# A change to a kernel

A Trainium2 kernel in Tile. Each change is traced through the code before it is run; then its result is given, and at the end why.

## The inputs

From the reference program:

~~~python
D_MODEL = 1024
BATCH = 1
SEQ = 1024
DEPTH = 1
N_HEADS = 16
HEAD_DIM = D_MODEL // N_HEADS
D_ATTN = N_HEADS * HEAD_DIM
BLOCK_Q = 128
SB_SCALE = HEAD_DIM ** -0.5
POOL_WINDOWS = (2, 4, 8, 16)
N_POOL_GROUPS = len(POOL_WINDOWS)
D_POOL = D_MODEL
POOL_GROUP_DIM = D_POOL // N_POOL_GROUPS
SPLITS = (D_ATTN, D_ATTN, D_ATTN, D_ATTN, D_POOL, D_POOL, D_MODEL, D_MODEL)
IN_COLS = sum(SPLITS)
EPS = 1e-6
kernel_name = "hybrid_stickbreak_pool_block"
_drawn_inputs = setup_inputs
def setup_inputs(seed: int = 0) -> dict:
    key = jax.random.key(seed)
    ks = jax.random.split(key, 13)
    f32 = jnp.float32
    nrm = lambda k, shape, s: jax.random.normal(k, shape, f32) * s
    return {
        "x": nrm(ks[0], (BATCH, SEQ, D_MODEL), 1.0),
        "c": nrm(ks[1], (BATCH, D_MODEL), 1.0),
        "norm_gain": 1.0 + nrm(ks[2], (DEPTH, D_MODEL), 0.05),
        "w_ada": nrm(ks[3], (DEPTH, D_MODEL, 3 * D_MODEL), 0.5 * D_MODEL ** -0.5),
        "b_ada": nrm(ks[4], (DEPTH, 3 * D_MODEL), 0.01),
        "w_in": nrm(ks[5], (DEPTH, D_MODEL, IN_COLS), D_MODEL ** -0.5),
        "pool_w": nrm(ks[6], (DEPTH, N_POOL_GROUPS, POOL_GROUP_DIM, POOL_GROUP_DIM), POOL_GROUP_DIM ** -0.5),
        "pool_scale": 1.0 + nrm(ks[7], (DEPTH, D_POOL), 0.1),
        "w_branch_a": nrm(ks[8], (DEPTH, D_ATTN, D_MODEL), D_ATTN ** -0.5),
        "w_branch_b": nrm(ks[9], (DEPTH, D_POOL, D_MODEL), D_POOL ** -0.5),
        "w_out": nrm(ks[10], (DEPTH, D_MODEL, D_MODEL), D_MODEL ** -0.5),
        "final_gain": 1.0 + nrm(ks[11], (D_MODEL,), 0.05),
    }
def setup_inputs(seed=0):
    import zlib
    import numpy as np
    out = dict(_drawn_inputs(seed))
    spreads = {}
    factors = {'norm_gain': 5.294, 'b_ada': 8.0, 'pool_scale': 5.329}
    for name, (base, spread) in spreads.items():
        noise = np.random.default_rng([zlib.crc32(name.encode()), seed]).standard_normal(out[name].shape)
        drawn = base * np.exp(spread * noise) if base else spread * noise
        out[name] = __import__('jax').numpy.asarray(drawn.astype(out[name].dtype))
    for name, factor in factors.items():
        out[name] = (out[name] * factor).astype(out[name].dtype)
    return out
~~~

## The kernel

This version passes the check below.

~~~python
from contextlib import ExitStack
from itertools import cycle
import concourse.bass as bass
import concourse.tile as tile
from concourse import mybir
from concourse._compat import with_exitstack
from concourse.masks import make_identity
F32 = mybir.dt.float32
F32R = mybir.dt.float32r
AF = mybir.ActivationFunctionType
ALU = mybir.AluOpType
PSUM = bass.MemoryType.PSUM
P = 128
D = 1024
S = 1024
KB = D // P
NP = 8
QUANTA = (70,) * 8
GATES = (0, 1, 2, 1, 2, 1, 1, 2)
HT_ORDER = ((0, 0), (0, 2), (1, 0), (1, 2), (0, 1), (0, 3), (1, 1), (1, 3))
LEAD = {0: 3, 1: 3, 2: 3, 3: 3}
NBE = (4, 4)
SHARE = (7,) * 8
DEPTH = 2
FIRST = (32, 30)
Z_TAGS = ("z",)
BANKS = {"pj": 2, "z": 2, "av": 2, "tr": 2}
NWT = 4
PLAIN = 8
LO_V = (1, 1, 1, 1, 1, 1, 1, 0)
LO_PB = (1, 1, 1, 1, 1, 1, 2, 2)
DIFFS = {1: 0, 4: 1, 7: 2, 10: 3}
HD = 64
LOAD_WO = (0, 0, 0, 1, 1, 2, 2, 2)
WHOLE, G2 = 2, 1
BUSY = 2
EPS = 1e-6
WINDOWS = (2, 4, 8, 16)
CQ, CK, CV, CZA, CU, CZB, CMA, CMB = (8 * i for i in range(8))
@with_exitstack
def block_kernel(ctx, tc, a, out):
    nc = tc.nc
    v, act, gp = nc.vector, nc.scalar, nc.gpsimd
    def pool(name, **kw):
        return tc.tile_pool(name=name, bufs=1, reuse_waits="tile", **kw)
    const = ctx.enter_context(pool("const"))
    big = ctx.enter_context(pool("big"))
    wts = ctx.enter_context(pool("wts"))
    dram = ctx.enter_context(tc.tile_pool(name="dram", bufs=1, space=bass.MemoryType.DRAM))
    psp = ctx.enter_context(tc.tile_pool(name="psp", bufs=2, space=PSUM))
    def bank(tag, name):
        return psp.tile([P, 512], F32, tag=tag, bufs=BANKS[tag], name=name)
    ga_d = dram.tile([NP, P, S], F32, name="ga_d")
    sa_d = dram.tile([KB, P, S], F32, name="sa_d")
    g_d = dram.tile([1, D], F32, name="g_d")
    v_d = dram.tile([NP, P, 8, 4 * HD], F32, name="v_d")
    sb_d = dram.tile([KB, P, S], F32, name="sb_d")
    pb_d = dram.tile([KB, P, S], F32, name="pb_d")
    u_d = dram.tile([KB, P, S], F32, name="u_d")
    wl_d = dram.tile([5 * KB, P, D], F32, name="wl_d")
    ident = const.tile([P, P], F32, name="ident")
    make_identity(nc, ident)
    ones = const.tile([P, P], F32, name="ones")
    gp.memset(ones, 1.0)
    mhalf = const.tile([P, 8], F32, name="mhalf")
    gp.memset(mhalf, -0.5)
    vecs = const.tile([P, 40], F32, name="vecs")
    nc.sync.dma_start(vecs, a["vecs"])
    c_v, gain_v, psc_v = vecs[:, 0:8], vecs[:, 8:16], vecs[:, 16:24]
    bada_v = vecs[:, 24:40]
    pinned = [False]
    def order(op):
        def issue(*args, **kw):
            ins = op(*args, **kw)
            if pinned[0]:
                tc.keep_in_program_order(ins)
        return issue
    mm = order(nc.tensor.matmul)
    def transpose(dst, src):
        order(nc.tensor.transpose)(dst, src, ident)
    def split(src, shape, pl, tag, bufs, hi_eng, lo_eng, name):
        hl = pl.tile([shape[0], 2] + list(shape[1:]), F32R, tag=tag, bufs=bufs, name=name)
        hi, lo = hl[:, 0], hl[:, 1]
        copy_to(hi_eng, hi, src)
        lo_eng.tensor_tensor(lo, src, hi.bitcast(F32), op=ALU.subtract)
        return hi, lo
    def copy_to(eng, dst, src):
        if eng is act:
            act.copy(dst, src)
        elif eng is gp:
            gp.tensor_scalar(dst, src, 1.0, 0.0, op0=ALU.mult, op1=ALU.add)
        else:
            v.tensor_copy(dst, src)
    def load_w(src, name, hi_eng, lo_eng):
        raw = wts.tile([P, KB, P], F32, tag="raw", bufs=2, name=name + "_raw")
        nc.sync.dma_start(raw.rearrange("p k c -> p (k c)"), src)
        return split(raw, [P, KB, P], wts, "whl", 2, hi_eng, lo_eng, name)
    tiles = []
    gates = [c + j for j in range(KB) for c in (CMA, CMB)]
    for p in range(NP):
        tiles += [CK + p, CQ + p] + [gates.pop(0) for _ in range(GATES[p])] + [CZA + p]
    tiles += gates
    early_lo = iter(range(PLAIN, len(tiles)))
    def make_lo(pl, n, tag=None):
        for _ in range(n):
            i = next(early_lo)
            if tag:
                raw, hi = (pl.tile([P, D], t_, tag=tag, bufs=5, name=f"l{i}_{n_}") for n_, t_ in (("raw", F32), ("hi", F32R)))
            else:
                raw = pl.tile([P, D], F32, tag="lraw", bufs=3, name=f"l{i}_raw")
                hi = pl.tile([P, D], F32R, tag="lhi", bufs=1, name=f"l{i}_hi")
            nc.sync.dma_start(raw, a["w_in"][tiles[i]])
            act.copy(hi, raw)
            v.tensor_sub(raw.bitcast(F32R), raw, hi.bitcast(F32))
            nc.sync.dma_start(wl_d[i], raw)
    def load_parts(i, name):
        if i < PLAIN:
            return load_w(a["w_in"][tiles[i]], name, act, gp)
        raw = wts.tile([P, KB, P], F32, tag="raw", bufs=2, name=name + "_raw")
        nc.sync.dma_start(raw.rearrange("p k c -> p (k c)"), a["w_in"][tiles[i]])
        hl = wts.tile([P, 2, KB, P], F32R, tag="whl", bufs=2, name=name)
        nc.sync.dma_start(hl[:, 1].rearrange("p k c -> p (k c)").bitcast(F32), wl_d[i])
        act.copy(hl[:, 0], raw)
        return hl[:, 0], hl[:, 1]
    def mm3(ps, whl, mhl, kbs, mov, first=True, last=True):
        (wh, wl), (mh, ml) = whl, mhl
        n = len(kbs)
        for i, kb in enumerate(kbs):
            for j, (w, m) in enumerate(((wh, mh), (wh, ml), (wl, mh))):
                mm(
                    ps, w[:, kb], mov(m, kb),
                    start=first and i == 0 and j == 0, stop=last and i == n - 1 and j == 2,
                )
    hT = big.tile([P, 2, KB, S], F32R, tag="hm", bufs=1, name="hT")
    h_hi, h_lo = hT[:, 0], hT[:, 1]
    def hmov(sh):
        return lambda m, kb: m[:, kb, sh * 512:sh * 512 + 512]
    def project(ct, name, use, he, le):
        whl = load_w(a["w_in"][ct], name, he, le)
        for sh in range(2):
            ps = bank("pj", f"{name}_{sh}")
            mm3(ps, whl, (h_hi, h_lo), range(KB), hmov(sh))
            use(sh, ps)
    def sigmoid_out(pl, bufs, dst, name):
        def use(sh, ps):
            sg = pl.tile([P, 512], F32, tag="sg", bufs=bufs, name=f"{name}_sg{sh}")
            tc.keep_in_program_order(act.activation(sg, ps, AF.Sigmoid))
            act.dma_start(dst[:, sh * 512:sh * 512 + 512], sg)
        return use
    def copy_out(pl, bufs, dst, name):
        def use(sh, ps):
            sg = pl.tile([P, 512], F32, tag="sg", bufs=bufs, name=f"{name}_sg{sh}")
            act.copy(sg, ps)
            act.dma_start(dst[:, sh * 512:sh * 512 + 512], sg)
        return use
    early = ExitStack()
    first = early.enter_context(pool("first", side="right"))
    with pool("init") as init:
        sig = const.tile([P, 8], F32, name="csig")
        act.activation(sig, c_v, AF.Sigmoid)
        sc = const.tile([P, 8], F32, name="csilu")
        v.tensor_mul(sc, c_v, sig)
        affb = const.tile([P, 8], F32, name="affb")
        v.scalar_tensor_tensor(affb, bada_v[:, 8:16], 1.0, gain_v, ALU.add, ALU.mult)
        crow = init.tile([P, D], F32, tag="vjunk", bufs=1, name="crow")[0:1]
        nc.sync.dma_start(crow, a["c_row"])
        scb = init.tile([P, D], F32, name="scb")
        idle = bank("av", "idle")
        for _ in range(BUSY):
            mm(idle[:, :P], ones, ident, start=True, stop=True)
        crows = [bank("tr", f"crow{hf}") for hf in range(2)]
        for hf in range(2):
            mm(crows[hf], ones[0:1, :], crow[:, hf * 512:hf * 512 + 512], start=True, stop=True)
        def spread():
            for hf in range(2):
                sigb = init.tile([P, 512], F32, tag="hf", bufs=2, name=f"sigb{hf}")
                order(act.activation)(sigb, crows[hf], AF.Sigmoid)
                order(v.tensor_mul)(scb[:, hf * 512:hf * 512 + 512], crows[hf], sigb)
        mods = init.tile([P, KB, 2], F32, name="mods")
        mod = [mods[:, kb] for kb in range(KB)]
        xe = [init.tile([P, D + 1], F32, name=f"x{sb}") for sb in range(4)]
        for x_ in xe:
            gp.memset(x_[:, D:], (EPS * D) ** 0.5)
        xs = [x_[:, :D] for x_ in xe]
        def load(dst, src):
            tc.keep_in_program_order(nc.sync.dma_start(dst, src))
        def load_x(sb):
            if sb in (4, 6):
                pr = init.tile([P, 2, D], F32, tag="wa", bufs=3, name=f"x{sb}")
                xs.extend([pr[:, 0], pr[:, 1]])
            load(xs[sb], a["x"][sb * P:(sb + 1) * P, :])
        stats = {}
        def square_x(sb):
            st = stats[sb] = init.tile([P, 4], F32, tag="st", bufs=4, name=f"st{sb}")
            junk = init.tile([P, D + 1], F32, tag="junk", bufs=1, name=f"junk{sb}")[:, :D + (sb < 4)]
            order(act.activation)(junk, xs[sb] if sb > 3 else xe[sb], AF.Square, scale=D ** -0.5, accum_out=st[:, 0:1])
            if sb > 3:
                gp.tensor_scalar(st[:, 0:1], st[:, 0:1], 1.0, EPS, op0=ALU.mult, op1=ALU.add)
            gp.tensor_tensor(st[:, 2:3], st[:, 0:1], mhalf[:, 0:1], op=ALU.pow)
        def scale_x(sb, cl=slice(0, D)):
            order(v.tensor_scalar_mul)(xs[sb][:, cl], xs[sb][:, cl], stats[sb][:, 2:3])
        was = {}
        def load_mod(kb, parts=(slice(0, 2),)):
            if kb not in was:
                was[kb] = init.tile([P, 2, D], F32, tag="wa", bufs=3, name=f"wa{kb}")
            for i in parts:
                load(was[kb][:, i].rearrange("p k c -> p (k c)"), a["w_mod"][kb][:, i.start * D:i.stop * D])
        accs_m = {}
        def modulation(kb, parts_=(0, 1)):
            wa = was[kb]
            if kb not in accs_m:
                accs_m[kb] = init.tile([P, 2], F32, tag="acc", bufs=2, name=f"acc{kb}")
            acc = accs_m[kb]
            for i in parts_:
                vj = init.tile([P, D], F32, tag="vjunk", bufs=1, name=f"mj{kb}_{i}")
                order(v.scalar_tensor_tensor)(vj, wa[:, i], 1.0, scb, ALU.mult, ALU.mult, accum_out=acc[:, i:i + 1])
                if kb == 0 and i == 0:
                    order(v.tensor_add)(mod[0][:, 0:1], acc[:, 0:1], bada_v[:, 0:1])
                elif kb == 0:
                    order(v.scalar_tensor_tensor)(mod[0][:, 1:2], acc[:, 1:2], gain_v[:, 0:1], affb[:, 0:1], ALU.mult, ALU.add)
                elif i == 0:
                    order(act.activation)(mod[kb][:, 0:1], acc[:, 0:1], AF.Identity, bias=bada_v[:, kb:kb + 1])
                else:
                    order(act.activation)(mod[kb][:, 1:2], acc[:, 1:2], AF.Identity, bias=affb[:, kb:kb + 1], scale=gain_v[:, kb:kb + 1])
            if parts_[-1] == 1:
                del was[kb]
        xts = {}
        def turn_x(sh, kb):
            pt = xts[sh, kb] = bank(("tr", "av")[kb % 2], f"xt{sh}_{kb}")
            for i in range(4):
                transpose(pt[:, i * P:(i + 1) * P], xs[4 * sh + i][:, kb * P:(kb + 1) * P])
        def make_h(sh, kb, lo_eng):
            hf = init.tile([P, 512], F32, tag="hf", bufs=2, name=f"hf{sh}_{kb}")
            order(act.activation)(hf, xts.pop((sh, kb)), AF.Identity, bias=mod[kb][:, 0:1], scale=mod[kb][:, 1:2])
            sl = slice(sh * 512, sh * 512 + 512)
            order(act.copy)(h_hi[:, kb, sl], hf)
            lows[kb] = hf
            if lo_eng:
                low_h(sh, kb, lo_eng)
        lows = {}
        def low_h(sh, kb, lo_eng):
            hf, sl = lows.pop(kb), slice(sh * 512, sh * 512 + 512)
            order(lo_eng.tensor_sub)(h_lo[:, kb, sl], hf, h_hi[:, kb, sl].bitcast(F32))
        NA = 6
        tags = ("pj", "pj", "z", "z", "av", "tr")
        wg, maps, halves = {}, {}, {}
        def load_map(g):
            maps[g] = init.tile([P, 2, 256], F32, tag="praw", bufs=2, name=f"praw{g}")
            load(maps[g], a["pool_w"][g].rearrange("(k p) d -> p k d", p=P))
        def load_half(g, hf, raw=None):
            if raw is None:
                raw = wts.tile([P, D], F32, tag="raw", bufs=2, name=f"wt{g}_{hf}_raw")
            load(raw, a["w_ut"][g, hf])
            halves[g, hf] = raw.rearrange("p (c k) -> p c k", c=2)
        def split_map(g):
            hl = init.tile([P, 2, 2, 256], F32R, tag="phl", bufs=1, name=f"phl{g}")
            order(act.copy)(hl[:, 0], maps[g])
            order(v.tensor_sub)(hl[:, 1], maps[g], hl[:, 0].bitcast(F32))
            maps[g] = hl
        def split_half(g, hf):
            raw = halves[g, hf]
            hl = halves[g, hf] = wts.tile([P, 2, 2, 512], F32R, tag="whl", bufs=2, name=f"wt{g}_{hf}")
            order(act.copy)(hl[:, 0], raw)
            order(v.tensor_sub)(hl[:, 1], raw, hl[:, 0].bitcast(F32))
        def mapped(g, q, tag):
            if g not in wg:
                wg[g] = first.tile([P, 2, KB, 256], F32R, tag="wg", bufs=4, name=f"wg{g}")
            ps = bank(tag, f"wm{g}_{q}")
            th, ml = halves[g, q // 2], maps[g]
            for e in range(2):
                ks = slice((2 * q + e) % 4 * P, (2 * q + e) % 4 * P + P)
                pairs = [(th[:, cb, ks], ml[:, cb]) for cb in range(2)] if g < WHOLE else [
                    (th[:, i, cb, ks], ml[:, j, cb]) for i, j in ((0, 0), (0, 1), (1, 0)) for cb in range(2)]
                for n, (l, r) in enumerate(pairs):
                    mm(ps[:, e * 256:e * 256 + 256], l, r, start=n == 0, stop=n == len(pairs) - 1)
            def out(which=(0, 1)):
                dst = wg[g][:, :, 2 * q:2 * q + 2].rearrange("p i k d -> p i (k d)")
                if 0 in which:
                    order(act.copy)(dst[:, 0], ps)
                if 1 in which:
                    order(v.tensor_sub)(dst[:, 1], ps, dst[:, 0].bitcast(F32))
            return out
        def parts(i):
            sl = slice(i % 2 * P, i % 2 * P + P)
            return wg[i // 2][:, 0, :, sl], wg[i // 2][:, 1, :, sl]
        use = [copy_out(first, 2, u_d[i], f"u{i}") for i in range(KB)]
        load_half(0, 0)
        load_map(0)
        load_half(0, 1)
        load_x(0)
        load_map(1)
        t1 = wts.tile([P, 2, KB * P], F32, tag="whl", bufs=2, name="wt1")
        load_half(1, 0, t1[:, 0])
        load_x(1)
        load_mod(0, [slice(0, 1)])
        load_x(2)
        load_mod(0, [slice(1, 2)])
        load_x(3)
        load_half(1, 1, t1[:, 1])
        load_mod(1)
        load_mod(2)
        pinned[0] = True
        hi, lo_ = (0,), (1,)
        spread()
        m00 = mapped(0, 0, "pj")
        square_x(0)
        m00(hi)
        m00(lo_)
        m01 = mapped(0, 1, "pj")
        m01(hi)
        scale_x(0)
        m01(lo_)
        m02 = mapped(0, 2, "z")
        square_x(1)
        m02()
        scale_x(1)
        m03 = mapped(0, 3, "z")
        modulation(0, (0,))
        m03()
        square_x(2)
        m10 = mapped(1, 0, "pj")
        m10(hi)
        m11 = mapped(1, 1, "pj")
        modulation(0, (1,))
        load_mod(3)
        load_map(2)
        for hf in range(2):
            load_half(2, hf)
        square_x(3)
        scale_x(2, slice(0, P))
        m10(lo_)
        m11(hi)
        scale_x(3, slice(0, P))
        m11(lo_)
        m12 = mapped(1, 2, "z")
        turn_x(0, 0)
        scale_x(2, slice(P, D))
        scale_x(3, slice(P, D))
        make_h(0, 0, None)
        m13 = mapped(1, 3, "z")
        turn_x(0, 1)
        m12(hi)
        modulation(1)
        load_mod(4)
        low_h(0, 0, v)
        m12(lo_)
        m13(hi)
        m13(lo_)
        make_h(0, 1, None)
        whl = {i: parts(i) for i in range(4)}
        accs = [bank(tags[i], f"ua{i}") for i in range(4)]
        h = (h_hi, h_lo)
        sl = slice(0, 512)
        for kb in range(KB):
            new = kb == G2 + 3
            if new:
                for i in (4, 5):
                    whl[i] = parts(i)
                    accs.append(bank(tags[i], f"ua{i}"))
            todo = [(i, k) for i in range(len(accs)) for k in range(0 if i > 3 and new else kb, kb + 1)]
            for n, (i, k) in enumerate(todo):
                mm(accs[i], whl[i][0][:, k], h_hi[:, k, sl], start=k == 0, stop=False)
                mm(accs[i], whl[i][1][:, k], h_hi[:, k, sl], start=False, stop=False)
            if kb + 2 < KB:
                turn_x(0, kb + 2)
                modulation(kb + 2)
                if kb + 5 < KB:
                    load_mod(kb + 5)
            if kb + 1 < KB:
                low_h(0, kb + 1, v)
            for i, k in todo:
                mm(accs[i], whl[i][0][:, k], h_lo[:, k, sl], start=False, stop=k == KB - 1)
            if kb + 2 < KB:
                make_h(0, kb + 2, None)
            if kb == G2:
                split_map(2)
                for hf in range(2):
                    split_half(2, hf)
            if kb in (G2 + 1, G2 + 2):
                for q in (0, 1):
                    mapped(2, 2 * (kb - G2 - 1) + q, ("av", "tr")[q])()
            if kb == 3:
                load_map(3)
                for hf in range(2):
                    load_half(3, hf)
            if kb == KB - 2:
                for sb in range(4, 8):
                    load_x(sb)
                split_map(3)
                for hf in range(2):
                    split_half(3, hf)
                for sb in range(4, 8):
                    square_x(sb)
                    scale_x(sb)
        for q in range(4):
            mapped(3, q, ("av", "tr")[q % 2])()
        for i in (6, 7):
            whl[i] = parts(i)
        pinned[0] = False
        for i in range(NA):
            use[i](0, accs[i])
        for i in range(NA, KB):
            ps = bank("pj", f"u{i}_0")
            mm3(ps, whl[i], h, range(KB), hmov(0))
            use[i](0, ps)
        for kb in range(KB):
            turn_x(1, kb)
            make_h(1, kb, v)
    invn = const.tile([P, 16], F32, name="invn")
    for j in range(16):
        gp.memset(invn[:, j:j + 1], 1.0 / (16 - j))
    dhls = {}
    def make_d(j):
        win = WINDOWS[j // 2]
        u = dif.tile([P, S + 16], F32, tag="u", bufs=2, name=f"u{j}")
        v.memset(u[:, S:], 0.0)
        nc.sync.dma_start(u[:, :S], u_d[j])
        cur, n, step = u, S + 16, 1
        while step < win:
            nxt = dif.tile([P, S + 16], F32, tag="win", bufs=2, name=f"win{j}_{step}")
            n -= step
            v.tensor_add(nxt[:, :n], cur[:, :n], cur[:, step:step + n])
            cur, step = nxt, 2 * step
        t0 = S - win + 1
        d = dif.tile([P, S], F32, tag="d", bufs=5, name=f"d{j}")
        v.scalar_tensor_tensor(d[:, :t0], cur[:, :t0], 1.0 / win, u[:, :t0], ALU.mult, ALU.subtract)
        tl = dif.tile([P, 16], F32, tag="tl", bufs=2, name=f"tl{j}")
        v.tensor_mul(tl[:, :win - 1], cur[:, t0:S], invn[:, 16 - win + 1:])
        v.tensor_sub(d[:, t0:], tl[:, :win - 1], u[:, t0:S])
        dhls[j] = d
    with pool("vp") as vp:
        def load_wv(hf, k2):
            raw = wts.tile([P, 2, 512], F32, tag="raw", bufs=2, name=f"wv{hf}_{k2}_raw")
            nc.sync.dma_start(raw.rearrange("p k c -> p (k c)"), a["w_v"][hf, k2])
            return split(raw, [P, 2, 512], vp, "wv", 6, act, v, f"wv{hf}_{k2}")
        wv = [[load_wv(0, k2) for k2 in range(4)]]
        for i in reversed(range(KB)):
            ps = bank("pj", f"u{i}_1")
            mm3(ps, whl[i], h, range(KB), hmov(1))
            use[i](1, ps)
            make_lo(vp, 1)
        early.close()
        diffs = ExitStack()
        dif = diffs.enter_context(pool("dif", side="right"))
        for hf in range(2):
            if hf == 0:
                wv.append([load_wv(1, k2) for k2 in range(4)])
            for sb in range(8):
                ss = slice(sb * P, (sb + 1) * P)
                ps = bank("pj", f"v{sb}_{hf}")
                for kb in range(KB):
                    hh, hl = h_hi[:, kb, ss], h_lo[:, kb, ss]
                    wh, wl = (w[:, kb % 2] for w in wv[hf][kb // 2])
                    for n, (l, w) in enumerate(((hh, wh), (hh, wl), (hl, wh))):
                        mm(ps, l, w, start=kb == 0 and n == 0, stop=kb == KB - 1 and n == 2)
                vo = dif.tile([P, 8, 2, HD], F32R, tag="vo", bufs=3, name=f"vo{sb}_{hf}")
                pv = ps.rearrange("p (h d) -> p h d", d=HD)
                act.copy(vo[:, :, 0], pv)
                v.tensor_sub(vo[:, :, 1], pv, vo[:, :, 0].bitcast(F32))
                nc.sync.dma_start(
                    v_d[4 * hf:4 * hf + 4, :, sb].rearrange("n p c -> p n c"),
                    vo.rearrange("p (n h) i d -> p n (h i d)", h=2).bitcast(F32),
                )
                make_lo(vp, LO_V[sb])
                if 8 * hf + sb in DIFFS:
                    make_d(DIFFS[8 * hf + sb])
    with pool("pb") as pb:
        gb = pb.tile([P, 2, KB, S], F32R, name="gb")
        for j in range(KB):
            if j not in dhls:
                make_d(j)
            zs = [pb.tile([P, 512], F32, tag="zs", bufs=3, name=f"zs{j}_{sh}") for sh in range(2)]
            def silu(sh, ps):
                z, sl = zs[sh], slice(sh * 512, sh * 512 + 512)
                act.activation(z, ps, AF.Sigmoid)
                v.tensor_mul(z, ps, z)
                v.scalar_tensor_tensor(z, dhls[j][:, sl], psc_v[:, j:j + 1], z, ALU.mult, ALU.mult)
                act.copy(gb[:, 0, j, sl], z)
                v.tensor_sub(gb[:, 1, j, sl], z, gb[:, 0, j, sl].bitcast(F32))
            project(CZB + j, f"wzb{j}", silu, act, v)
            del dhls[j]
        gacc, bg = (dif.tile([P, S + 16], F32, tag="u", bufs=2, name=n)[:, :D] for n in ("gacc", "bg"))
        nc.sync.dma_start(bg, a["b_gate"].broadcast_to([P, D]))
        for j in range(KB):
            sm = [pb.tile([P, 512], F32, tag="zs", bufs=3, name=f"sm{j}_{sh}") for sh in range(2)]
            whl = load_w(a["w_branch_b"][j], f"wb{j}", v, gp)
            wg = wts.tile([P, D], F32, tag="raw", bufs=2, name=f"wg{j}")
            nc.sync.dma_start(wg, a["w_gate"][j * P:(j + 1) * P, :])
            if j == 0:
                v.tensor_scalar_mul(gacc, wg, sc[:, 0:1])
            else:
                v.scalar_tensor_tensor(gacc, wg, sc[:, j:j + 1], gacc, ALU.mult, ALU.add)
            for sh in range(2):
                ps = bank("pj", f"pb{j}_{sh}")
                mm3(ps, whl, (gb[:, 0], gb[:, 1]), range(KB), hmov(sh))
                act.copy(sm[sh], ps)
                nc.sync.dma_start(pb_d[j][:, sh * 512:sh * 512 + 512], sm[sh])
            make_lo(dif, LO_PB[j], "d")
        for hf in range(2):
            sl = slice(hf * 512, hf * 512 + 512)
            ps = bank("z", f"gate{hf}")
            mm(ps, ones, gacc[:, sl], start=True, stop=True)
            v.tensor_add(bg[:, sl], ps, bg[:, sl])
        nc.sync.dma_start(g_d, bg[0:1, :])
    diffs.close()
    logits = ExitStack()
    atz = logits.enter_context(pool("atz", side="right"))
    with pool("at") as at:
        pair = {}
        klz = [atz.tile([P, 2, S], F32R, name=f"kl{i}") for i in range(2)]
        for t_ in klz:
            for h in range(2):
                gp.memset(t_[64 * (1 - h):64 * (1 - h) + 64, h].bitcast(F32), 0.0)
        def pair_tiles(p, use):
            def tile_(tag, shape, dt=F32R, pl=atz):
                return pl.tile([P] + shape, dt, tag=tag, bufs=2, name=f"{tag}_{p}")
            if use is use_k:
                pair[p] = dict(kh=tile_("kh", [2, S]), kl=klz[p % 2])
            elif use is use_q:
                pair[p]["q"] = [tile_(f"q{h}", [S]) for h in range(2)]
            elif use is use_za:
                pair[p].update(vv=tile_("vv", [8, 2, 2, HD], pl=at), za=tile_("za", [S], F32, at))
        def half(h):
            return slice(64 * h, 64 * h + 64)
        def use_q(p, sh, ps):
            qs, sl = pair[p]["q"], slice(sh * 512, sh * 512 + 512)
            for h in range(2):
                r, o = half(h), half(1 - h)
                act.copy(qs[h][r, sl], ps[r])
                v.tensor_sub(qs[h][o, sl], ps[r], qs[h][r, sl].bitcast(F32))
        def use_k(p, sh, ps):
            kh, kl, sl = pair[p]["kh"], pair[p]["kl"], slice(sh * 512, sh * 512 + 512)
            for h in range(2):
                r, o = half(h), half(1 - h)
                act.copy(kh[r, h, sl], ps[r])
                v.tensor_sub(kl[r, h, sl], ps[r], kh[r, h, sl].bitcast(F32))
                act.dma_start(kh[o, h, sl].bitcast(F32), kh[r, h, sl].bitcast(F32))
        def load_v(p):
            nc.sync.dma_start(pair[p]["vv"].rearrange("p b h i d -> p (b h i d)").bitcast(F32), v_d[p].rearrange("p b c -> p (b c)"))
        def use_za(p, sh, ps):
            z = pair[p]["za"][:, sh * 512:sh * 512 + 512]
            act.activation(z, ps, AF.Sigmoid)
            v.tensor_mul(z, ps, z)
        def projections():
            todo = []
            gates = [(c + j, j, d_) for j in range(KB) for c, d_ in ((CMA, sa_d), (CMB, sb_d))]
            for p in range(NP):
                todo += [(CK + p, p, use_k), (CQ + p, p, use_q)]
                todo += [gates.pop(0) for _ in range(GATES[p])]
                todo.append((CZA + p, p, use_za))
            todo += gates
            ws = {}
            def load(i):
                if i < len(todo) and i not in ws:
                    ct = todo[i][0]
                    assert ct == tiles[i]
                    ws[i] = load_parts(i, f"w{ct}_{i}")
            for i, (ct, p, use) in enumerate(todo):
                load(i)
                load(i + 1)
                pair_tiles(p, use)
                if use is use_za:
                    load_v(p)
                gate = use not in (use_k, use_q, use_za)
                if gate:
                    out_ = sigmoid_out(at, 3, use[p], f"m{ct}")
                for sh in range(2):
                    ps = bank("pj", f"p{ct}_{sh}")
                    for kb in range(KB):
                        wh, wl = ws[i]
                        for n, (w, m) in enumerate(((wh, h_hi), (wh, h_lo), (wl, h_hi))):
                            mm(ps, w[:, kb], m[:, kb, sh * 512:sh * 512 + 512], start=kb == 0 and n == 0, stop=kb == KB - 1 and n == 2)
                        if kb < KB - 1:
                            yield (ct, sh, kb)
                    if gate:
                        out_(sh, ps)
                    else:
                        use(p, sh, ps)
                    yield (ct, sh, KB - 1)
                del ws[i]
        def load_ga(sh, ps):
            ga = []
            for p in ps:
                r_ = fing.tile([P, 512], F32, tag="gr", bufs=3, name=f"gr{sh}_{p}")
                ins = (act if sh == 0 else nc.sync).dma_start(r_, ga_d[p][:, sh * 512:sh * 512 + 512])
                if sh == 1:
                    tc.keep_in_program_order(ins)
                g_ = fing.tile([P, 2, 512], F32R, tag="ga", bufs=12, name=f"ga{sh}_{p}")
                act.copy(g_[:, 0], r_)
                v.tensor_sub(g_[:, 1], r_, g_[:, 0].bitcast(F32))
                ga.append(g_)
            return ga
        unit_rows = {}
        z_tags = cycle(Z_TAGS)
        def z_items(u):
            p, h, t = u
            st = pair[p]
            rows = unit_rows[u] = []
            for qb in (2 * t, 2 * t + 1):
                n0 = qb * P
                W = S - n0
                om = atz.tile([P, S], F32, tag="om", bufs=2, name=f"om{p}_{h}_{qb}")
                g = t // 2
                be = at.tile([P, S - 512 * g], F32, tag=f"be{g}", bufs=NBE[g], name=f"be{p}_{h}_{qb}")
                nch = (W + 511) // 512
                b0 = 0
                for i in range(nch):
                    n = -(-((W - b0) // P) // (nch - i)) * P
                    zp = bank(next(z_tags), f"z{p}_{h}_{qb}_{i}")
                    ks, qsl = slice(n0 + b0, n0 + b0 + n), slice(n0, n0 + P)
                    mm(zp[:, :n], st["q"][h][:, qsl], st["kh"][:, h, ks], start=True, stop=False)
                    mm(zp[:, :n], st["q"][h][:, qsl], st["kl"][:, h, ks], start=False, stop=True)
                    act.activation(om[:, b0:b0 + n], zp[:, :n], AF.Sigmoid, scale=-0.125)
                    act.activation(be[:, b0:b0 + n], zp[:, :n], AF.Sigmoid, scale=0.125)
                    b0 += n
                    if i == 0:
                        for tl, fill in ((om, 1.0), (be, 0.0)):
                            gp.affine_select(out=tl[:, :P], in_=tl[:, :P], pattern=[[1, P]], compare_op=ALU.is_gt, fill=fill, base=0, channel_multiplier=-1)
                    if i == nch - 1:
                        v.tensor_tensor_scan(om[:, :W], om[:, :W], om[:, :W], 1.0, ALU.mult, ALU.min)
                        v.tensor_mul(be[:, 1:W], be[:, 1:W], om[:, :W - 1])
                        rows.append(be)
                    yield
        def turn(u, kp):
            p, h, t = u
            rows, k0 = unit_rows[u], 2 * t
            pt = bank("tr", f"wt{p}_{h}_{t}_{kp}")
            blocks, off = [], 0
            for kb in (2 * kp, 2 * kp + 1):
                qn = min(2, kb - k0 + 1)
                for i in range(qn):
                    col = (kb - k0 - i) * P
                    transpose(pt[:, off + i * P:off + (i + 1) * P], rows[i][:, col:col + P])
                blocks.append((kb, off, qn * P))
                off += qn * P
            wt = at.tile([P, 2, 512], F32R, tag="wt", bufs=NWT, name=f"wt{p}_{h}_{t}_{kp}")
            act.copy(wt[:, 0, :off], pt[:, :off])
            v.tensor_sub(wt[:, 1, :off], pt[:, :off], wt[:, 0, :off].bitcast(F32))
            return wt, blocks if kp > t else blocks[::-1]
        def product(u, kp, wt, blocks):
            p, h, t = u
            vv = pair[p]["vv"]
            if kp == t:
                avs[u] = bank("av", f"av{p}_{h}_{t}").rearrange("p (a q) -> p a q", a=2)
            for j, (kb, o, n) in enumerate(blocks):
                mm(
                    avs[u][:, :, :n], vv[:, kb, h].rearrange("p a d -> p (a d)"), wt[:, :, o:o + n],
                    start=kp == t and j == 0, stop=kp == 3 and j == 1,
                )
        def finish(u):
            p, h, t = u
            del unit_rows[u]
            av, r = avs.pop(u), half(h)
            if h == 0:
                both[t] = at.tile([P, 256], F32, tag="tp", bufs=3, name=f"tp{p}_{t}")
            tp = both[t]
            act.copy(tp[r], av[64:128, 0])
            for i in range(2):
                v.tensor_add(tp[r], av[0:64, i], tp[r])
            if h == 1:
                sl = slice(t * 256, t * 256 + 256)
                gp.tensor_mul(tp, tp, pair[p]["za"][:, sl])
                nc.sync.dma_start(ga_d[p][:, sl], tp)
            if (h, t) == HT_ORDER[-1]:
                del pair[p]
        avs = {}
        both = {}
        units = [(p, h, t) for p in range(NP) for h, t in HT_ORDER]
        ahead = {}
        for i, u in enumerate(units):
            ahead.setdefault(i - LEAD[u[2]], []).append(u)
        proj = projections()
        def fill(n):
            for _ in range(n):
                if next(proj, None) is None:
                    return
        def n_z(u):
            return 4 if u[2] < 2 else 2
        chunks = [(u, kp) for u in units for kp in range(u[2], 4)]
        turned_ = []
        def turn_next():
            c = len(turned_)
            if c < len(chunks):
                turned_.append(turn(*chunks[c]))
        def av_items(u):
            c = chunks.index((u, u[2]))
            for kp in range(u[2], 4):
                turn_next()
                yield
                product(u, kp, *turned_[c])
                turned_[c] = None
                c += 1
                if kp == 3:
                    finish(u)
                yield
        def first_items():
            for _ in range(DEPTH):
                turn_next()
                yield
        def step(zus, i, quanta):
            gens = [(z_items(zu), n_z(zu)) for zu in zus]
            if i == -1:
                gens.append((first_items(), DEPTH))
            if i >= 0:
                gens.append((av_items(units[i]), 2 * (4 - units[i][2])))
            order = sorted(((k + 0.5) / n, j) for j, (g, n) in enumerate(gens) for k in range(n))
            done = 0
            for k, (_, j) in enumerate(order):
                next(gens[j][0])
                upto = quanta * (k + 1) // len(order)
                fill(upto - done)
                done = upto
            for g, _ in gens:
                assert next(g, None) is None
        fill(FIRST[0])
        pinned[0] = True
        early_ = sorted(s_ for s_ in ahead if s_ < 0)
        for n, s_ in enumerate(early_):
            step(ahead[s_], s_, FIRST[1] * (n + 1) // len(early_) - FIRST[1] * n // len(early_))
        for p in range(NP):
            used = 0
            for k in range(8):
                upto = QUANTA[p] * sum(SHARE[:k + 1]) // sum(SHARE)
                step(ahead.get(p * 8 + k, []), p * 8 + k, upto - used)
                used = upto
                if p * 8 + k == max(ahead):
                    logits.close()
                    fing = ctx.enter_context(pool("fing", side="right"))
                    ga = load_ga(0, range(NP - 1))
        pinned[0] = False
        ga += load_ga(0, [NP - 1])
        fill(10000)
    with pool("fin") as fin:
        def load_wo(kb):
            wr = fin.tile([P, D], F32, tag="wor", bufs=2, name=f"wor{kb}")
            nc.sync.dma_start(wr, a["w_out"][kb * P:(kb + 1) * P, :])
            tc.keep_in_program_order(act.copy(wo[:, 0, kb], wr))
            v.tensor_sub(wo[:, 1, kb], wr, wo[:, 0, kb].bitcast(F32))
        bg = fin.tile([P, D], F32, name="bg")
        nc.sync.dma_start(bg, g_d.broadcast_to([P, D]))
        fg = fin.tile([P, D], F32, name="fg")
        nc.sync.dma_start(fg, a["final_gain"].broadcast_to([P, D]))
        wo = big.tile([P, 2, KB, D], F32R, tag="hm", bufs=1, name="wo")
        wo_blocks = iter(range(KB))
        for sh in range(2):
            sl = slice(sh * 512, sh * 512 + 512)
            ms = []
            for j in range(KB):
                whl = load_w(a["w_branch_a"][j], f"wa{sh}_{j}", act, v)
                s_ = fin.tile([P, 512], F32, tag="s_", bufs=2, name=f"s{sh}_{j}")
                nc.sync.dma_start(s_, sa_d[j][:, sl])
                m_ = fin.tile([P, 512], F32, tag="m_", bufs=2, name=f"m{sh}_{j}")
                nc.sync.dma_start(m_, sb_d[j][:, sl])
                b_ = fin.tile([P, 512], F32, tag="b_", bufs=2, name=f"b{sh}_{j}")
                nc.sync.dma_start(b_, pb_d[j][:, sl])
                v.tensor_mul(m_, m_, b_)
                ps = bank("pj", f"pa{sh}_{j}")
                n = 0
                for p in range(NP):
                    for w, m in ((whl[0], ga[p][:, 0]), (whl[0], ga[p][:, 1]), (whl[1], ga[p][:, 0])):
                        mm(ps, w[:, p], m, start=n == 0, stop=n == 23)
                        n += 1
                v.tensor_mul(s_, ps, s_)
                v.tensor_add(m_, m_, s_)
                ms.append(split(m_, [P, 512], fin, "mhl", 8, v, v, f"mhl{sh}_{j}"))
                if sh == 0:
                    for _ in range(LOAD_WO[j]):
                        load_wo(next(wo_blocks))
            if sh == 0:
                ga = load_ga(1, range(NP))
            for i in range(4):
                sb = 4 * sh + i
                ss = slice(i * P, (i + 1) * P)
                y = fin.tile([P, D], F32, tag="y", bufs=2, name=f"y{sb}")
                nc.sync.dma_start(y, a["x"][sb * P:(sb + 1) * P, :])
                q = fin.tile([P, 8], F32, tag="qq", bufs=2, name=f"qq{sb}")
                edges = (0, 512, 896, 1024) if sb == 7 else (0, 512, 1024)
                pieces = [slice(b0, b1) for b0, b1 in zip(edges, edges[1:])]
                for c_, cl in enumerate(pieces):
                    w_ = cl.stop - cl.start
                    ps = bank(("z", "tr")[c_ % 2], f"o{sb}_{c_}")[:, :w_]
                    n = 0
                    for kb in range(KB):
                        mh, ml = ms[kb][0][:, ss], ms[kb][1][:, ss]
                        for l, w in ((mh, wo[:, 0, kb, cl]), (mh, wo[:, 1, kb, cl]), (ml, wo[:, 0, kb, cl])):
                            mm(ps, l, w, start=n == 0, stop=n == 23)
                            n += 1
                    t_ = fin.tile([P, 512], F32, tag="t_", bufs=2, name=f"t{sb}_{c_}")[:, :w_]
                    v.tensor_mul(t_, ps, bg[:, cl])
                    v.tensor_add(y[:, cl], y[:, cl], t_)
                    if sb == 7 and c_ > 0:
                        v.scalar_tensor_tensor(t_, y[:, cl], 1.0, y[:, cl], ALU.mult, ALU.mult, accum_out=q[:, c_:c_ + 1])
                    else:
                        act.activation(t_, y[:, cl], AF.Square, accum_out=q[:, c_:c_ + 1])
                    if c_ == 0:
                        gp.tensor_scalar(q[:, 3:4], q[:, 0:1], 1.0 / D, EPS, op0=ALU.mult, op1=ALU.add)
                    else:
                        v.scalar_tensor_tensor(q[:, 3 + c_:4 + c_], q[:, c_:c_ + 1], 1.0 / D, q[:, 2 + c_:3 + c_], ALU.mult, ALU.add)
                    if sb == 7:
                        (gp if c_ == 0 else v).tensor_mul(y[:, cl], y[:, cl], fg[:, cl])
                gp.tensor_tensor(q[:, 7:8], q[:, 2 + len(pieces):3 + len(pieces)], mhalf[:, 0:1], op=ALU.pow)
                for hf in range(2):
                    cl = slice(hf * 512, hf * 512 + 512)
                    o_ = out[sb * P:(sb + 1) * P, cl]
                    if sb < 7:
                        v.scalar_tensor_tensor(y[:, cl], y[:, cl], q[:, 7:8], fg[:, cl], ALU.mult, ALU.mult)
                        nc.sync.dma_start(o_, y[:, cl])
                    elif hf == 0:
                        act.mul(y[:, cl], y[:, cl], q[:, 7:8])
                        act.dma_start(o_, y[:, cl])
                    else:
                        v.tensor_scalar_mul(y[:, cl], y[:, cl], q[:, 7:8])
                        nc.sync.dma_start(o_, y[:, cl])
def kernel(x, c, norm_gain, w_ada, b_ada, w_in, pool_w, pool_scale,
           w_branch_a, w_branch_b, w_out, final_gain):
    import numpy as np
    import concourse.bacc as bacc
    from concourse.bass_utils import run_bass_kernel_spmd
    def cols(t):
        return np.asarray(t).reshape(-1, P).T
    def col_tiles(w):
        w = np.asarray(w)
        k, n = w.shape
        t = w.reshape(k // P, P, n // P, P).transpose(2, 1, 0, 3)
        return np.ascontiguousarray(t).reshape(n // P, P, k)
    b = np.asarray(b_ada)[0]
    wm = np.asarray(w_ada)[0]
    w_mod = wm[:, :2 * D].reshape(D, 2, KB, P).transpose(2, 3, 1, 0)
    b_mod = cols(b[:2 * D])
    w_v = np.asarray(w_in)[0][:, 2 * D:3 * D].reshape(4, 2, P, 2, 512).transpose(3, 0, 2, 1, 4)
    w_ut = np.asarray(w_in)[0][:, CU * P:CU * P + D].reshape(2, 512, 4, 2, P).transpose(2, 0, 4, 3, 1)
    arrays = {
        "x": np.ascontiguousarray(np.asarray(x)[0, ::-1]),
        "vecs": np.ascontiguousarray(np.concatenate(
            [cols(np.asarray(c)[0]), cols(np.asarray(norm_gain)[0]), cols(np.asarray(pool_scale)[0]), b_mod], axis=1)),
        "c_row": np.ascontiguousarray(np.asarray(c)[0][None]),
        "b_gate": np.ascontiguousarray(b[2 * D:][None]),
        "final_gain": np.ascontiguousarray(np.asarray(final_gain)[None]),
        "w_mod": np.ascontiguousarray(w_mod).reshape(KB, P, 2 * D),
        "w_gate": np.ascontiguousarray(wm[:, 2 * D:]),
        "w_in": col_tiles(np.asarray(w_in)[0]),
        "w_ut": np.ascontiguousarray(w_ut).reshape(4, 2, P, D),
        "w_v": np.ascontiguousarray(w_v).reshape(2, 4, P, D),
        "pool_w": np.ascontiguousarray(np.asarray(pool_w)[0]),
        "w_branch_a": col_tiles(np.asarray(w_branch_a)[0]),
        "w_branch_b": col_tiles(np.asarray(w_branch_b)[0]),
        "w_out": np.ascontiguousarray(np.asarray(w_out)[0]),
    }
    nc = bacc.Bacc("TRN2", target_bir_lowering=False, num_devices=1, dynamic_dma_scratch_size=2048)
    aps = {k: nc.dram_tensor(f"in_{k}", t.shape, F32, kind="ExternalInput").ap() for k, t in arrays.items()}
    out = nc.dram_tensor("out_y", (S, D), F32, kind="ExternalOutput").ap()
    with tile.TileContext(nc, schedule_with_timeline_sim=True) as tc:
        block_kernel(tc, aps, out)
    r = run_bass_kernel_spmd(nc, [{f"in_{k}": t for k, t in arrays.items()}], core_ids=[0])
    y = np.asarray(r.results[0]["out_y"])
    return np.ascontiguousarray(y[::-1])[None]
~~~

## The check

Each version is built for the chip and then run in the instruction-level simulator with its race detector on. The run must end, and the outputs must be finite and agree with the reference within bounds. A version can fail by a data race, a semaphore race, a deadlock, NaN or inf, wrong values, a read of memory that it has not written, or a refusal by the build. The simulator fills memory that was never written with NaN and refuses most reads of bytes that still belong to an earlier tile. Tile gives a tile its slot at its first write; tiles of one tag take their slots in the order in which the code first writes them, while other ready work may be reordered; a deadlock over slots is found when the kernel is built. The race detector takes semaphore waits and drains, with what follows from them, as order. Queue order serves between TensorE's matmuls and transposes, except in the row-tile case below; on another engine it does not order a compute instruction's write after an earlier compute instruction's read, whatever the distance. It also counts as data races, when nothing orders them, two engines on one PSUM bank and 32-partition quadrant, reads included; two matmuls from different row tiles of one tiling mode into one bank and quadrant; and two Pool instructions in which different Q7 cores both read or both write the same 16 partitions, the cores being counted from each operand's start partition. A wait on an engine's compute instruction covers its earlier compute instructions. Most reads of SBUF or PSUM bytes last written under another tensor's name are refused, padding included.

## Change 1, to the kernel above

~~~diff
--- before.py
+++ after.py
@@ -533,7 +533,9 @@
             for h in range(2):
                 r, o = half(h), half(1 - h)
                 act.copy(kh[r, h, sl], ps[r])
-                v.tensor_sub(kl[r, h, sl], ps[r], kh[r, h, sl].bitcast(F32))
+                behind.append(lambda r=r, h=h: order(v.tensor_sub)(kl[r, h, sl], ps[r], kh[r, h, sl].bitcast(F32)))
+                if p == 0:
+                    flush()
                 act.dma_start(kh[o, h, sl].bitcast(F32), kh[r, h, sl].bitcast(F32))
         def load_v(p):
             nc.sync.dma_start(pair[p]["vv"].rearrange("p b h i d -> p (b h i d)").bitcast(F32), v_d[p].rearrange("p b c -> p (b c)"))
@@ -590,6 +592,10 @@
                 v.tensor_sub(g_[:, 1], r_, g_[:, 0].bitcast(F32))
                 ga.append(g_)
             return ga
+        behind = []
+        def flush():
+            while behind:
+                behind.pop(0)()
         unit_rows = {}
         z_tags = cycle(Z_TAGS)
         def z_items(u):
@@ -618,7 +624,7 @@
                             gp.affine_select(out=tl[:, :P], in_=tl[:, :P], pattern=[[1, P]], compare_op=ALU.is_gt, fill=fill, base=0, channel_multiplier=-1)
                     if i == nch - 1:
                         v.tensor_tensor_scan(om[:, :W], om[:, :W], om[:, :W], 1.0, ALU.mult, ALU.min)
-                        v.tensor_mul(be[:, 1:W], be[:, 1:W], om[:, :W - 1])
+                        behind.append(lambda be=be, om=om, W=W: order(v.tensor_mul)(be[:, 1:W], be[:, 1:W], om[:, :W - 1]))
                         rows.append(be)
                     yield
         def turn(u, kp):
@@ -635,7 +641,8 @@
                 off += qn * P
             wt = at.tile([P, 2, 512], F32R, tag="wt", bufs=NWT, name=f"wt{p}_{h}_{t}_{kp}")
             act.copy(wt[:, 0, :off], pt[:, :off])
-            v.tensor_sub(wt[:, 1, :off], pt[:, :off], wt[:, 0, :off].bitcast(F32))
+            order(v.tensor_sub)(wt[:, 1, :off], pt[:, :off], wt[:, 0, :off].bitcast(F32))
+            flush()
             return wt, blocks if kp > t else blocks[::-1]
         def product(u, kp, wt, blocks):
             p, h, t = u
@@ -712,6 +719,8 @@
                 done = upto
             for g, _ in gens:
                 assert next(g, None) is None
+            if i < 0:
+                flush()
         fill(FIRST[0])
         pinned[0] = True
         early_ = sorted(s_ for s_ in ahead if s_ < 0)
~~~

### Trace

1. The diff, hunk by hunk.
 - `use_k`: the subtraction into `kl` (SBUF, from a `pj` PSUM bank and `kh`) goes to a list; for `p == 0` it is flushed at once. The `act.dma_start` on `kh` keeps its place.
 - New `behind` list and `flush()`.
 - `z_items`: the in-place multiply of `be` by `om` goes to the list.
 - `turn`: the subtraction into `wt[:, 1]` passes through `order`, then `flush()` runs.
 - `step`: a flush at the end where `i < 0`.

2. Names. Do the lambdas catch the right objects? The first binds `r` and `h`; `kl`, `kh`, `sl`, `ps` are locals of one `use_k` call and are not reassigned. The second binds `be`, `om`, `W`. `step` has a local `order = sorted(...)`, but the lambdas sit in `use_k` and `z_items`, which see the outer `order`. `behind` and `flush` exist before `fill(FIRST[0])` first runs the generator. Closed.

3. Legality. The operands and the engine are the old ones: one PSUM input plus one SBUF input, or two SBUF inputs. No shape, tag or size changes, so there is no space question.

4. When does `turn` run? Each `av_items` begins every pair with `turn_next`. Turns per unit of a pair are 4, 2, 4, 2, 3, 1, 3, 1, and `DEPTH` puts them two chunks ahead. Quanta per step: `QUANTA` 70 with equal shares gives totals 8, 17, 26, 35, 43, 52, 61, 70.

5. Is a `be` turned before its multiply is issued? `turn` transposes first and flushes last, so an earlier flush is needed. Step i makes rows of unit i+3.
 - Step -1: `first_items` turns unit 0, made in step -3 and flushed at that step's end.
 - Step 0 turns unit 0 chunks 2 and 3, then unit 1 (made in step -2, flushed).
 - Step 1 turns unit 2, made in step -1, flushed at its end.
 - Step 4 turns unit 4's chunk 2, unit 5, then unit 6. Unit 6 was made in step 3; the first turn of step 4 has already flushed it.
 - Step 6 turns unit 6's chunk 2, unit 7, then unit 8, made in step 5. The first turn again flushes before unit 8.
 - The first turn of any step concerns unit i or i+1, whose rows are from step i-2 or before, with a turn in step i-1 between.
 The pattern repeats each eight steps. Every transpose reads a multiplied row.

6. Slots of `om`, two per tag. A third first write placed before the deferred read of the first would wait on a later instruction. Each unit has two rows, so row 1 of a step needs row 1 of the step before, and row 2 likewise.
 - Negative steps flush at their end: closed.
 - Step 0 (z items at .25, .75; turns at .0625, .3125, .5625, .8125): both reads flushed within the step, before step 1's first item at .125.
 - Step 1 (z at .125, .375, .625, .875; turns .125, .625): row 1 ends at .375, flushed at .625; row 2 ends at .875, flushed at .0625 of step 2, ahead of the write at .25.
 - Step 5 (one turn, .25): rows end at .375 and .875, both flushed by step 6's turn at .083, ahead of its write at .25.
 - Step 6: row 2 ends at .75 and a turn also has .75. The tuple's second field puts generator 0, the z items, first, so the turn flushes it. Step 7's first write at .125 only needs row 1, flushed at .417.
 - Step 7: as step 5, with step 8's turn at .0625.
 No third write comes too early.

7. Does a multiply outlive `logits.close()`? It comes after step 60, which has z items at .25 and .75 for unit 63 and turns at .083, .417, .75. The tie again puts z first, and the flush in the turn empties the list. Eight chunks are left from unit 60 on, two of them already turned, so all three turns are real ones. Closed by the sort key.

8. Slots of `pj`, two banks. `use_k` runs at trip T; the next tile takes trips T+1 to T+8; the matmul reusing the bank is at T+9. The deferred reader must be issued within eight further trips.
 - Pair 0: trips 8 and 16 fall in `fill(32)`, where nothing turns; `if p == 0: flush()` closes it.
 - Pair 1: K starts at trip 48. Trip 56 lies in step -1 (52 to 62), flushed in that step's second turn, before trip 65. Trip 64 is in step 0, with four turns.
 - Longest gap: step 5 or 7, quanta 9 over 6 items, cumulative 1, 3, 4, 6, 7, 9. The turn is the second item, so 8 fills follow it; the next step opens with a turn. A `use_k` on the first of those has seven behind it, within eight.
 - Step 6's last turn leaves 3 fills, plus 1 before step 7's turn: 4.
 - Pair 7's K ends at trips 472 and 480, before `turn_next` runs out of chunks.
 So no matmul waits on a read issued after it.

9. Is `kl` written before a z matmul reads it? Pair 1's second half is at trip 64, its z starts in step 5. Pair 2: K ends at 128, z begins at 175. Pair 4: 272 against 315. Pair 7: 480 against 525. Turns lie between each, and the zeros in the other half come from the initial memsets. Writing later into `klz[p % 2]` cannot overtake readers of pair p-2.

10. The `kh` DMA is now issued before the subtraction. It reads `kh[r, h]` and writes `kh[o, h]`; the subtraction only reads `kh[r, h]`. Two reads and a disjoint write: no hazard.

11. Ordering on VectorE. The inputs of each pinned subtraction and multiply (act copy, transposes, scan, affine selects) are traced earlier, and the slot checks above show every release also points backwards. Is there a cycle through the unpinned VectorE work, such as the scan? The scan is traced before its multiply and needs nothing later. The Trainium skill's Vector page warns that its pipeline flush does not make a same-engine read after write safe; the scan to multiply pair touches tracked tiles, so Tile supplies that wait.

12. Weighing. The multiply still follows its scan and precedes its transposes, and arithmetic is unchanged. The riskiest new access is the deferred read of the `pj` bank, closed by the flush in `turn` within eight trips and by the `p == 0` flush; next is the `om` read at step 60, closed by the tie order. No fault was found, and the forecast is a pass.

Verdict before the run: it passes the check (chance of passing: 88 in 100).

### Result

The version passed the check.

## Why change 1 passed

A near version deadlocked:

~~~text
DeadlockException: Deadlock detected!
Tile vv_2_4623 (needed by I-4625, InstDMACopy from kernel.py::539) is waiting for a slot of tag 'vv' of pool 'at' (bufs=2); all of that tag's slots are held by vv_0_3120, vv_1_3743.
Tile p0_0_3046 (needed by I-3047, InstMatmult from kernel.py::74) is waiting for a slot of tag 'pj' of pool 'psp' (bufs=2); all of that tag's slots are held by p8_0_2981, p8_1_3010.
Tile w9_3_3117 (needed by I-3118, InstTensorCopy from kernel.py::89) is waiting for a slot of tag 'whl' of pool 'wts' (bufs=2); all of that tag's slots are held by w0_1_2977, w24_2_3041.
[cut]
~~~

From that version to this one:

~~~diff
--- before.py
+++ after.py
@@ -535,4 +535,6 @@
                 act.copy(kh[r, h, sl], ps[r])
                 behind.append(lambda r=r, h=h: order(v.tensor_sub)(kl[r, h, sl], ps[r], kh[r, h, sl].bitcast(F32)))
+                if p == 0:
+                    flush()
                 act.dma_start(kh[o, h, sl].bitcast(F32), kh[r, h, sl].bitcast(F32))
         def load_v(p):
~~~

The tightest place is the deferred `kl` subtraction of pair 0. It reads a `pj` bank, and `BANKS` gives that tag two. Tile `p8_0` is filled on trips 1 to 8, `p8_1` on 9 to 16, and `p0_0` needs a bank on trip 17. `fill(FIRST[0])` runs 32 trips before any `step`, so no `turn` and no `step` end can flush. In this version `if p == 0:` / `flush()` issues each subtraction inside `use_k`, ahead of that reuse.

The near version lacks exactly those two lines. Its message has `p0_0` waiting for a `pj` slot held by `p8_0` and `p8_1`. Their last reader would be issued only at the first flush, after `pinned[0] = True`. By then the z matmuls of step -3 have been traced. They read the `kl` that the subtraction writes, so it must wait for them. They also read the `q` tiles that `use_q` fills from `p0_0`, which closes the cycle. This link is read from the code; the printed part of the message does not name those instructions. The `vv` and `whl` waits are likely consequences.

The rule, from the message and the stated slot order, is that a tile cannot take a slot whose release is ordered behind work needing that tile. For later pairs the flushes in `turn`, or the one under `if i < 0`, come before the ninth following trip.

On a chip. No chip run of this version is shown, and a pass in the simulator leaves that open.

The trace in hindsight. Step 8 decided it: it counts the bank reuse at T+9 and names the `p == 0` flush for the 32 trips without a turn. Two of its numbers are off by one: "K starts at trip 48" should be 49, since pair 0 has three tiles of 16 trips, and "52 to 62" should be 53 to 62. Neither moves the use at trip 56 or the flush. Step 10's "is now issued before the subtraction" is false for pair 0, whose flush precedes the DMA; it holds for pairs 1 to 7. Recounted, the `om` slots, the tie at step 60 and the longest gap of eight fills stand. The pass settles that the build finds no slot cycle and the simulator no race.

To carry over. When the last read of a rotating PSUM tile is deferred to a list, count the trips to that bank's reuse against every flush, especially in a prologue where the usual flush point does not run.
